# A change to a kernel

A Trainium2 kernel in raw Bass. Each change is traced through the code before it is run; then its result is given, and at the end why.

## The inputs

From the reference program:

~~~python
D_MODEL = 1024
BATCH = 1
SEQ = 1024
DEPTH = 2
CHUNK = 64
Q_BLOCK = 128
N_MIXERS = 2
BRANCH_WIDTH = D_MODEL
IN_WIDTH = 4 * BRANCH_WIDTH
SB_HEADS = 16
SB_HEAD_DIM = BRANCH_WIDTH // SB_HEADS
DIFF_HEADS = 8
DIFF_HEAD_DIM = BRANCH_WIDTH // (2 * DIFF_HEADS)
N_DIFF_LAYERS = DEPTH // N_MIXERS
ALIBI_MAX_EXP = 8.0
RMS_EPS = 1e-6
NEG_INF = -1e30
kernel_name = "hybrid_stickbreak_diffattn_adaln_trunk"
_drawn_inputs = setup_inputs
def setup_inputs(seed: int = 0) -> dict:
    key = jax.random.key(seed)
    ks = jax.random.split(key, 12)
    d = D_MODEL
    f = jnp.float32
    x = jax.random.normal(ks[0], (BATCH, SEQ, d), f)
    c = jax.random.normal(ks[1], (BATCH, d), f)
    w_ada = jax.random.normal(ks[2], (DEPTH, d, 3 * d), f) * (0.5 * d ** -0.5)
    b_ada = jax.random.normal(ks[3], (DEPTH, 3 * d), f) * 0.01
    g_pre = 1.0 + 0.1 * jax.random.normal(ks[4], (DEPTH, d), f)
    g_post = 1.0 + 0.1 * jax.random.normal(ks[5], (DEPTH, d), f)
    w_in = jax.random.normal(ks[6], (DEPTH, d, IN_WIDTH), f) * d ** -0.5
    w_out = jax.random.normal(ks[7], (DEPTH, BRANCH_WIDTH, d), f) * BRANCH_WIDTH ** -0.5
    diff_lambda = 0.1 * jax.random.normal(ks[8], (N_DIFF_LAYERS, 4, DIFF_HEAD_DIM), f)
    diff_subln = 1.0 + 0.1 * jax.random.normal(ks[9], (N_DIFF_LAYERS, 2 * DIFF_HEAD_DIM), f)
    return {"x": x, "c": c, "w_ada": w_ada, "b_ada": b_ada, "g_pre": g_pre, "g_post": g_post,
            "w_in": w_in, "w_out": w_out, "diff_lambda": diff_lambda, "diff_subln": diff_subln}
def setup_inputs(seed=0):
    import zlib
    import numpy as np
    out = dict(_drawn_inputs(seed))
    spreads = {}
    factors = {'b_ada': 3.234}
    for name, (base, spread) in spreads.items():
        noise = np.random.default_rng([zlib.crc32(name.encode()), seed]).standard_normal(out[name].shape)
        drawn = base * np.exp(spread * noise) if base else spread * noise
        out[name] = __import__('jax').numpy.asarray(drawn.astype(out[name].dtype))
    for name, factor in factors.items():
        out[name] = (out[name] * factor).astype(out[name].dtype)
    return out
~~~

## The kernel

This version passes the check below. Parts that the changes do not touch are left out, as marked.

~~~python
import math
import concourse.bass as bass
from concourse import mybir
F32 = mybir.dt.float32
F32R = mybir.dt.float32r
BF16 = mybir.dt.bfloat16
I32 = mybir.dt.int32
ALU = mybir.AluOpType
ACT = mybir.ActivationFunctionType
AX = mybir.AxisListType
P = 128
D = 1024
S = 1024
KT = D // P
NT = S // P
HALF = 512
PAIRS = D // P
HD = 64
GW = 2 * P
NG = NT // 2
# ... lines 21 to 24 left out
DEPTH = 2
CREDIT = 32
AHEAD = NT // 2
MULS = 3
GROUP = MULS * KT
KB = 1024
def done(n):
    return CREDIT + 1 + n
# ... lines 33 to 41 left out
def schedule(z, qk, v, lag):
    steps = range(len(z))
    def end(parts, group):
        return next(s for s in steps if parts[s][1] >= (group + 1) * GROUP)
    z_end = [end(z, half) for half in range(2)]
    u_end = [end(qk, g) for g in range(4)] + [end(v, half) for half in range(2)]
    split = [0, z_end[1] + lag, u_end[1] + lag, u_end[3] + lag]
    return ([[half for half in range(2) if z_end[half] == s] for s in steps],
            [[divmod(g, 2) for g in range(6) if u_end[g] == s] for s in steps],
            [[kind for kind in range(4) if split[kind] == s] for s in steps])
def trunk(nc, x, c, w_ada, b_ada, g_pre, g_post, w_in, w_out, diff_lambda, diff_subln, out):
    base = (nc.sbuf_base + 63) // 64 * 64
    placed = {}
    def sb(name, shape, dtype, kb):
        placed[name] = nc.alloc_sbuf_tensor_at(name, shape, dtype, offset=base + int(kb * KB))
        return placed[name]
# ... lines 58 to 112 left out
    proj = [Projection(nc, m, w_in[layer], "sd"[layer]) for layer in range(DEPTH)]
    prepare(nc, m, sb, x, c, w_ada, b_ada, g_pre, g_post, diff_lambda, diff_subln, proj[0])
    outp = [OutProjection(nc, m, sb, layer) for layer in range(DEPTH)]
    stick_breaking(nc, m, proj[0], outp[0], w_out[0], w_ada, gate_rows)
    project_out(nc, m, sb, 0, outp[0], x, x1, gate_rows, proj[1])
    differential(nc, m, proj[1], outp[1], w_out[1])
    project_out(nc, m, sb, 1, outp[1], x1, out, gate_rows, None)
def prepare(nc, m, sb, x, c, w_ada, b_ada, g_pre, g_post, diff_lambda, diff_subln, proj):
# ... lines 121 to 149 left out
    with nc.Block() as block:
# ... lines 151 to 176 left out
        def _(act):
            with nc.allow_non_contiguous_dma(reason="small vectors, feature on the partition"):
                act.dma_start(cond_in[:, :], c.rearrange("b (k p) -> p (b k)", p=P)).then_inc(small_in, 16)
                for layer in range(DEPTH):
                    act.dma_start(m["ada_cols"][:, layer, :],
                                  b_ada[layer, :].rearrange("(k p) -> p k", p=P)).then_inc(small_in, 16)
                    act.dma_start(m["g_cols"][:, layer, 0:KT],
                                  g_pre[layer, :].rearrange("(k p) -> p k", p=P)).then_inc(small_in, 16)
                    act.dma_start(m["g_cols"][:, layer, KT:2 * KT],
                                  g_post[layer, :].rearrange("(k p) -> p k", p=P)).then_inc(small_in, 16)
# ... lines 187 to 297 left out
class Modulation:
    def __init__(self, nc, m, layer, tag):
        self.nc, self.m, self.layer = nc, m, layer
# ... lines 301 to 304 left out
    def columns(self, k):
        return self.m["mul_col"][self.layer][:, k:k + 1], self.m["add_col"][self.layer][:, k:k + 1]
# ... lines 307 to 334 left out
class Projection:
# ... lines 336 to 345 left out
        for kind in range(2):
# ... lines 347 to 350 left out
        for kind in range(2):
            act.wait_ge(self.loaded[kind], 16)
            self.nc.scalar.activation(self.m["w_hi"][kind][:, :, :], self.m["w_raw"][kind][:, :, :],
                                      ACT.Copy).then_inc(self.hi_done, 1)
    def first_lo(self, dve):
        for kind in range(2):
            dve.wait_ge(self.hi_done, done(kind))
            self.nc.vector.tensor_tensor(self.m["w_lo"][kind][:, :, :], self.m["w_raw"][kind][:, :, :],
                                         self.m["w_hi"][kind][:, :, :].bitcast(F32),
                                         ALU.subtract).then_inc(self.lo_done, 1)
    def load(self, sp, pair, kind):
        s = kind % 2
        sp.wait_ge(self.group_done, done(8 * pair + 2 * (kind - 2) + 1))
        sp.dma_start(self.m["w_raw"][s][:, :, :],
                     self.w_in[:, bass.ds(kind * D + pair * P, P)].rearrange("(k p) f -> p k f", p=P)
                     ).then_inc(self.loaded[s], 16)
    def split_hi(self, act, pair, kind):
        s = kind % 2
        act.wait_ge(self.loaded[s], 32 * pair + 16 * (kind // 2) + 16)
        act.wait_ge(self.group_done, done(8 * pair + 2 * (kind - 2) + 1))
        self.nc.scalar.activation(self.m["w_hi"][s][:, :, :], self.m["w_raw"][s][:, :, :],
                                  ACT.Copy).then_inc(self.hi_done, 1)
    def split_lo(self, pool, pair, kind):
        s = kind % 2
        pool.wait_ge(self.hi_done, done(4 * pair + kind))
        self.nc.gpsimd.tensor_tensor(self.m["w_lo"][s][:, :, :], self.m["w_raw"][s][:, :, :],
                                     self.m["w_hi"][s][:, :, :].bitcast(F32), ALU.subtract).then_inc(self.lo_done, 1)
    def multiply(self, pe, pair, first, last, modulation=None):
        m, nc = self.m, self.nc
        for n in range(first, last):
# ... lines 381 to 386 stand in the diff
                    pe.wait_ge(self.hi_done, done(4 * pair + kind))
                    pe.wait_ge(self.lo_done, done(4 * pair + kind))
                if kind == 0:
# ... lines 390 to 396 stand in the diff
            mm = nc.tensor.matmul(self.bank[half][:, :], w[:, k, :], h[:, k, half * HALF:(half + 1) * HALF],
                                  start=(i == 0), stop=(i == GROUP - 1))
            if i == GROUP - 1:
                mm.then_inc(self.group_done, 1)
    def keep(self, engine, pair, kind, half, pack):
        if kind == 0:
            engine.wait_ge(pack.lo_done, done(4 * pair - 1))
            engine.wait_ge(pack.hi_done, done(6 * pair - 1))
            engine.wait_ge(pack.key_lo_done, done(2 * pair - 1))
        engine.wait_ge(self.group_done, done(8 * pair + 2 * kind + half))
        dst = (self.m["uq"], self.m["uk"], self.m["uv"])[kind][:, half * HALF:(half + 1) * HALF]
        if engine is self.nc.vector:
            ins = self.nc.vector.tensor_copy(dst, self.bank[half][:, :])
        else:
            ins = self.nc.scalar.activation(dst, self.bank[half][:, :], ACT.Copy)
        ins.then_inc(self.u_done, 1)
class Packing:
    def __init__(self, nc, m, tag):
        self.nc, self.m = nc, m
        self.hi_done = nc.alloc_semaphore(f"{tag}_pack_hi_done")
        self.lo_done = nc.alloc_semaphore(f"{tag}_pack_lo_done")
        self.key_lo_done = nc.alloc_semaphore(f"{tag}_key_lo_done")
    def rows(self, h):
        return slice(HD * h, HD * h + HD), slice(HD - HD * h, 2 * HD - HD * h)
    def hi(self, act, n):
        own, other = self.rows(n % 2)
        src = self.m["uq" if n < 2 else "uk"]
        dst = self.m["q" if n < 2 else "k_hi"][n % 2]
# ... lines 425 to 446 left out
class OutProjection:
    def __init__(self, nc, m, sb, layer):
        self.nc, self.m = nc, m
        self.parked = [sb(f"o{layer}_parked{t}", [P, D], F32, 96 + 4 * t) for t in range(AHEAD)]
        self.y_hi = [sb(f"o{layer}_ahead_hi{s}", [P, KT, P], F32R, 112 + 8 * s) for s in range(2)]
        self.y_lo = [sb(f"o{layer}_ahead_lo{s}", [P, KT, P], F32R, 116 - 8 * s) for s in range(2)]
        self.bank = m["pm"][6:8]
        def sem(name):
            return nc.alloc_semaphore(f"o{layer}_{name}")
        self.weights_in = [sem(f"w_loaded{k}") for k in range(KT // 2)]
        self.weights_hi_done, self.weights_lo_done = sem("w_hi_done"), sem("w_lo_done")
        self.hi_done, self.lo_done, self.product, self.kept = sem("hi_done"), sem("lo_done"), sem("product"), sem("kept")
    def load_weights(self, sp, w_out):
        for k in range(0, KT, 2):
            sp.dma_start(self.m["wo_raw"][:, k:k + 2, :], w_out[k * P:(k + 2) * P, :]
                         .rearrange("(k p) f -> p k f", p=P)).then_inc(self.weights_in[k // 2], 16)
    def weights_hi(self, act, k):
        act.wait_ge(self.weights_in[k // 2], 16)
        self.nc.scalar.activation(self.m["wo_hi"][:, k, :], self.m["wo_raw"][:, k, :],
                                  ACT.Copy).then_inc(self.weights_hi_done, 1)
    def weights_lo(self, engine, k):
        engine.wait_ge(self.weights_hi_done, k + 1)
        engine.tensor_tensor(self.m["wo_lo"][:, k, :], self.m["wo_raw"][:, k, :], self.m["wo_hi"][:, k, :].bitcast(F32),
                             ALU.subtract).then_inc(self.weights_lo_done, 1)
    def split_hi(self, act, t):
        if t >= 2:
            act.wait_ge(self.product, done(2 * (t - 2) + 1))
        self.nc.scalar.activation(self.y_hi[t % 2][:, :, :], self.m["y"][:, :, t * P:(t + 1) * P],
                                  ACT.Copy).then_inc(self.hi_done, 1)
    def split_lo(self, dve, t):
        dve.wait_ge(self.hi_done, done(t))
        self.nc.vector.tensor_tensor(self.y_lo[t % 2][:, :, :], self.m["y"][:, :, t * P:(t + 1) * P],
                                     self.y_hi[t % 2][:, :, :].bitcast(F32), ALU.subtract).then_inc(self.lo_done, 1)
    def multiply(self, pe, first, last, proj):
# ... lines 481 to 488 stand in the diff
                    pe.wait_ge(self.lo_done, done(t))
                if t == 0:
                    pe.wait_ge(proj.sz_done, done(2 * (PAIRS - 1) + h))
                else:
                    pe.wait_ge(self.kept, 2 * (t - 1) + h + 1)
            y, w = ((self.y_hi, "wo_hi"), (self.y_hi, "wo_lo"), (self.y_lo, "wo_hi"))[part]
            mm = self.nc.tensor.matmul(self.bank[h][:, :], y[t % 2][:, k, :],
                                       self.m[w][:, k, h * HALF:(h + 1) * HALF], start=(i == 0), stop=(i == GROUP - 1))
            if i == GROUP - 1:
                mm.then_inc(self.product, 1)
    def keep(self, act, t, h):
        act.wait_ge(self.product, done(2 * t + (h if t < AHEAD - 1 else 1)))
        self.nc.scalar.activation(self.parked[t][:, h * HALF:(h + 1) * HALF], self.bank[h][:, :],
                                  ACT.Copy).then_inc(self.kept, 1)
def ahead(multiplies):
    return [[divmod(g, 2) for g in range(2 * AHEAD) if f < (g + 1) * GROUP <= l] for f, l in multiplies]
def stick_breaking(nc, m, proj, outp, w_out, w_ada, gate_rows):
    TILES = 2 * NT
    ORDER = [(t // 2 % 2, t // 4 * 2 + t % 2) for t in range(TILES)]
    CH = [len(widths(i)) for _, i in ORDER]
    CAT = [sum(CH[:t]) for t in range(TILES)]
    NCH = sum(CH)
    NB = NCH + 2
    LAG = 2
    STEPS = TILES + LAG + 1
    GROUPS = 2 * NG
    L, T, O = m["pm"][0:3], m["pm"][3:5], m["pm"][5]
# ... lines 516 to 525 left out
    MULTIPLY = shares(AHEAD * 2 * GROUP, [0] * 12 + [1] * (STEPS - 12))
# ... lines 527 to 531 left out
    o_done, part_done, y_done = sem("o_done"), sem("part_done"), sem("y_done")
# ... lines 533 to 539 left out
    modulation = Modulation(nc, m, 0, "s")
# ... lines 541 to 545 left out
    with nc.Block() as block:
        @block.sync
        def _(sp):
            for kind in range(2, 4):
                proj.load(sp, 0, kind)
            def ada(p, i):
                layer, at = (1, (3 * p + i) * P) if i < 3 else (0, 2 * D + p * P)
                sp.wait_ge(ada_summed, done(ADA * p + i - 1))
                sp.dma_start(m["ada_piece"][:, :, :], w_ada[layer, :, bass.ds(at, P)]
                             .rearrange("(k p) f -> p k f", p=P)).then_inc(ada_in, 16)
            with sp.Fori(0, PAIRS - 1) as p:
# ... lines 557 to 564 left out
            for i in range(2):
                ada(PAIRS - 1, i)
            sp.wait_ge(proj.group_done, done(8 * PAIRS - 1))
            outp.load_weights(sp, w_out)
            for i in range(2, ADA):
                ada(PAIRS - 1, i)
# ... lines 571 to 575 left out
        def _(pe):
            for q in (outp.product, proj.group_done, logits, turned, o_done, ada_done):
# ... lines 578 to 605 left out
            def values(p, g):
                h, gg = g % 2, g // 2
                pe.wait_ge(lo_done, done(NB * p + 2 + CAT[2 * g + 1] + CH[2 * g + 1] - 1))
                pe.wait_ge(summed, done(GROUPS * p + g - 1))
# ... lines 610 to 636 left out
            def pair(p, project):
                for s in range(STEPS):
# ... lines 639 to 643 left out
                    if not project:
                        outp.multiply(pe, MULTIPLY[s][0], sum(MULTIPLY[s]) // 2, proj)
# ... lines 646 to 650 left out
                    if not project:
                        outp.multiply(pe, sum(MULTIPLY[s]) // 2, MULTIPLY[s][1], proj)
            proj.multiply(pe, 0, 0, 6 * GROUP, modulation)
            with pe.Fori(0, PAIRS - 1) as p:
                pair(p, True)
            pair(PAIRS - 1, False)
# ... lines 657 to 659 left out
        def _(act):
            for q in (outp.hi_done, pack.hi_done, gates, hi_done, part_done, zsig):
# ... lines 662 to 674 left out
            def weights_hi(p, t):
                i = ORDER[t][1]
                for n, (k0, w) in enumerate(widths(i)):
                    b = 2 + CAT[t] + n
                    act.wait_ge(turned, done(NB * p + b))
                    if n == 0:
                        act.wait_ge(o_done, done(GROUPS * p + t // 2 - 1))
# ... lines 682 to 685 left out
            def other_part(p, g):
                h = g % 2
                own, other = slice(HD * h, HD * h + HD), slice(HD - HD * h, 2 * HD - HD * h)
                act.wait_ge(o_done, done(GROUPS * p + g))
                act.wait_ge(y_done, done(GROUPS * p + g - 1))
# ... lines 691 to 696 left out
            def values_hi(p):
                for b in range(2):
                    act.wait_ge(turned, done(NB * p + b))
                    act.wait_ge(o_done, done(GROUPS * p - 1))
# ... lines 701 to 710 left out
            def pair(p, project):
                for s in range(STEPS):
                    for t in () if project else AHEAD_AT[s]:
                        act.wait_ge(y_done, done(GROUPS * p + 2 * (t // 2) + 1))
                        outp.split_hi(act, t)
                    if s < TILES:
                        sigmoids(p, s)
                    if project:
                        for kind in SPLIT_AT[s]:
                            proj.split_hi(act, p + 1, kind)
                    if s == 1:
                        values_hi(p)
                    if s >= 4 and s % 2 == 0:
                        other_part(p, s // 2 - 2)
                    if LAG <= s < TILES + LAG:
                        weights_hi(p, s - LAG)
                    if s >= TILES and project:
                        for n in ((0, 1, 2, 3), (4, 5), ())[s - TILES]:
                            pack_hi(p + 1, n)
                    for half in Z_AT[s]:
                        z_gate(p, half)
                    for t, h in () if project else ahead(MULTIPLY)[s]:
                        outp.keep(act, t, h)
                    for k in () if project else range(*OUT[s]):
                        outp.weights_hi(act, k)
            modulation.scalar(act)
            for kind in range(2):
                proj.split_hi(act, 0, 2 + kind)
                for n in range(2):
                    pack_hi(0, 2 * kind + n)
            for n in range(4, 6):
                pack_hi(0, n)
# ... lines 743 to 748 stand in the diff
                      ada_kept, ada_summed, y_done):
                dve.sem_inc(q, CREDIT)
            for r in range(2):
                nc.vector.memset(m["stick"][r][:, S:S + 1], 1.0).then_inc(one_set, 1)
            modulation.vector(dve)
            def scan(p, t):
                i = ORDER[t][1]
                at = S - P * (i + 1)
                dve.wait_ge(gates, done(NCH * p + CAT[t] + CH[t] - 1))
                dve.wait_ge(weighted, done(TILES * p + t - 2))
                keep = m["b"][t % 2][:, at:S][:, ::-1]
                nc.vector.tensor_tensor_scan(m["stick"][t % 2][:, at:S][:, ::-1], keep, keep, 1.0, ALU.mult,
                                             ALU.bypass).then_inc(scanned, 1)
            def weights_lo(p, t):
                i = ORDER[t][1]
                for n, (k0, w) in enumerate(widths(i)):
                    b = 2 + CAT[t] + n
                    dve.wait_ge(hi_done, done(NB * p + b))
                    c0 = (t % 2) * P
                    js = slice(k0 // P, (k0 + w) // P)
                    nc.vector.tensor_tensor(m["wt_lo"][:, js, c0:c0 + P],
                                            T[b % 2][:, 0:w].rearrange("p (j q) -> p j q", q=P),
                                            m["wt_hi"][:, js, c0:c0 + P].bitcast(F32),
                                            ALU.subtract).then_inc(lo_done, 1)
            def add_parts(p, g):
                h, gg = g % 2, g // 2
                own = slice(HD * h, HD * h + HD)
                dve.wait_ge(part_done, done(GROUPS * p + g))
# ... lines 777 to 784 left out
                dve.wait_ge(summed, done(GROUPS * p + g))
                y = m["y"][own, :, :].rearrange("r k t -> r (k t)")[:, bass.ds(p * S + gg * GW, GW)]
                nc.vector.tensor_tensor(y, m["o_part"][own, :], y, ALU.mult).then_inc(y_done, 1)
# ... lines 788 to 797 left out
            def finish_ada():
# ... lines 799 to 806 left out
                dve.wait_ge(ada_kept, done(ADA * PAIRS - 1))
# ... lines 808 to 810 left out
                for layer in range(DEPTH):
                    cols = slice((3 * layer + 2) * KT, (3 * layer + 3) * KT)
                    link(tt(m["gate_col"][:, layer * KT:(layer + 1) * KT], ada[:, cols], g[:, layer, KT:2 * KT],
                            ALU.mult))
                dve.wait_ge(gate_turned, 1)
                dve.wait_ge(y_done, done(GROUPS * PAIRS - 1))
# ... lines 817 to 830 left out
            def pair(p, project):
                for s in range(STEPS):
                    for t in () if project else AHEAD_AT[s]:
                        outp.split_lo(dve, t)
                    if s >= 4 and s % 2 == 0:
                        add_parts(p, s // 2 - 2)
                    if LAG <= s < TILES + LAG:
                        weights_lo(p, s - LAG)
                    if s < TILES:
                        scan(p, s)
                    if s % 4 == 3 and s // 4 < ADA:
                        sum_ada(p, s // 4)
                    for half in Z_AT[s]:
                        z_gate(p, half)
                    if s == 1:
                        values_lo(p)
                    if project:
                        if s >= TILES:
                            for n in ((0, 1, 2), (3,), ())[s - TILES]:
                                pack.lo(dve, p + 1, n)
                        for kind, half in U_AT[s]:
                            keep_u(p + 1, kind, half)
                    for k in () if project else range(*OUT[s]):
                        if k % 2 == 0:
                            outp.weights_lo(dve, k)
            for kind in range(2):
                for half in range(2):
                    keep_u(0, kind, half)
            for n in range(4):
                pack.lo(dve, 0, n)
            for half in range(2):
                keep_u(0, 2, half)
# ... lines 863 to 868 stand in the diff
            for q in (weighted, ada_scaled):
                pool.sem_inc(q, CREDIT)
            pool.wait_ge(one_set, 2)
            def weigh(p, t):
                i = ORDER[t][1]
                at = S - P * (i + 1)
                pool.wait_ge(scanned, done(TILES * p + t))
                a = m["a"][ring(t)]
                nc.gpsimd.tensor_tensor(a[:, at:S], a[:, at:S], m["stick"][t % 2][:, at + 1:S + 1],
                                        ALU.mult).then_inc(weighted, 1)
            def scale_ada(p, i):
                pool.wait_ge(ada_in, 16 * (ADA * p + i) + 16)
                cond = m["cond"][:, :].rearrange("p (k o) -> p k o", o=1).broadcast_to([P, KT, P])
                nc.gpsimd.tensor_tensor(m["ada_piece"][:, :, :], m["ada_piece"][:, :, :], cond,
                                        ALU.mult).then_inc(ada_scaled, 1)
            def pair(p, project):
                for s in range(STEPS):
                    if s < TILES:
                        weigh(p, s)
                    for kind in SPLIT_AT[s] if project else ():
                        proj.split_lo(pool, p + 1, kind)
                    if s % 4 == 1 and s // 4 < ADA:
                        scale_ada(p, s // 4)
                    for k in () if project else range(*OUT[s]):
                        if k % 2:
                            outp.weights_lo(pool, k)
            modulation.gpsimd(pool)
            for kind in range(2, 4):
                proj.split_lo(pool, 0, kind)
            with pool.Fori(0, PAIRS - 1) as p:
                pair(p, True)
            pair(PAIRS - 1, False)
def differential(nc, m, proj, outp, w_out):
# ... lines 902 to 920 left out
    MULTIPLY = shares(AHEAD * 2 * GROUP, [0] * 7 + [1] * (STEPS - 7))
# ... lines 922 to 928 left out
    log_done, rs_done, normed, y_done = sem("log_done"), sem("rs_done"), sem("normed"), sem("y_done")
# ... lines 930 to 933 left out
    modulation = Modulation(nc, m, 1, "d")
# ... lines 935 to 944 left out
    with nc.Block() as block:
        @block.sync
        def _(sp):
            for kind in range(2, 4):
                proj.load(sp, 0, kind)
            with sp.Fori(0, PAIRS - 1) as p:
                for kind in range(4):
                    proj.load(sp, p + 1, kind)
            sp.wait_ge(proj.group_done, done(8 * PAIRS - 1))
            outp.load_weights(sp, w_out)
        @block.tensor
        def _(pe):
            for q in (outp.product, proj.group_done, logits, turned, o_done, sum_done):
# ... lines 958 to 979 left out
            def values(p, g):
                pe.wait_ge(lo_done, done(NB * p + 2 + BAT[2 * g + 1] + BCH[2 * g + 1] - 1))
                pe.wait_ge(log_done, done(NG * p + g - 1))
                tiles = 2 * g + 2
                for j in range(tiles):
                    c0 = P if j == tiles - 1 else 0
                    for i, (v, w) in enumerate(((0, "wt_hi"), (0, "wt_lo"), (1, "wt_hi"))):
                        mm = nc.tensor.matmul(O[:, c0:GW], m["v"][v][:, j, :], m[w][:, j, c0:GW],
                                              start=(j == 0 and i == 0), stop=(j == tiles - 1 and i == MULS - 1))
                mm.then_inc(o_done, 1)
            def sum_squares(p, g):
                pe.wait_ge(o_squared, done(NG * p + g))
                pe.wait_ge(o_kept, done(NG * p + g))
# ... lines 993 to 1007 left out
            def pair(p, project):
                for s in range(STEPS):
# ... lines 1010 to 1014 left out
                    if not project:
                        outp.multiply(pe, MULTIPLY[s][0], sum(MULTIPLY[s]) // 2, proj)
# ... lines 1017 to 1023 left out
                    if not project:
                        outp.multiply(pe, sum(MULTIPLY[s]) // 2, MULTIPLY[s][1], proj)
                    if s >= 4 and s % 2 == 0:
                        sum_squares(p, s // 2 - 2)
            proj.multiply(pe, 0, 0, 6 * GROUP, modulation)
            with pe.Fori(0, PAIRS - 1) as p:
                pair(p, True)
            pair(PAIRS - 1, False)
        @block.scalar
        def _(act):
            for q in (outp.hi_done, pack.hi_done, expd, hi_done, o_kept, o_squared, log_done, rs_done, zsig, b_scaled,
# ... lines 1035 to 1054 left out
            def weights_hi(p, t):
                for n, (k0, w) in enumerate(widths(t)):
                    b = 2 + BAT[t] + n
                    act.wait_ge(turned, done(NB * p + b))
                    if n == 0:
                        act.wait_ge(o_done, done(NG * p + t // 2 - 1))
# ... lines 1061 to 1064 left out
            def keep_output(p, g):
                act.wait_ge(o_done, done(NG * p + g))
                act.wait_ge(sum_done, done(NG * p + g - 2))
                if g == 0:
                    act.wait_ge(z_gated, done(p))
                else:
                    act.wait_ge(y_done, done(NG * p + g - 2))
                nc.scalar.activation(m["sub_sq"][g % 2][:, :], O[:, 0:GW], ACT.Square).then_inc(o_squared, 1)
                nc.scalar.activation(m["sub_o"][g % 2][:, :], O[:, 0:GW], ACT.Copy).then_inc(o_kept, 1)
            def inverse_root(p, g):
                act.wait_ge(sum_done, done(NG * p + g))
                nc.scalar.activation(m["sub_rs"][0][:, :], O[:, GW:2 * GW], ACT.Ln, scale=1.0 / P,
                                     bias=m["eps"][:, 0:1]).then_inc(log_done, 1)
                act.wait_ge(log_done, done(NG * p + g))
                act.wait_ge(normed, done(NG * p + g - 1))
                nc.scalar.activation(m["sub_rs"][1][:, :], m["sub_rs"][0][:, :], ACT.Exp,
                                     scale=-0.5).then_inc(rs_done, 1)
            def z_gate(p):
                y = m["y"][:, :, :].rearrange("r k t -> r (k t)")[:, bass.ds(p * S, S)]
                act.wait_ge(proj.sz_done, done(2 * p + 1))
                act.wait_ge(y_done, done(NG * p - 1))
                nc.scalar.activation(m["z_sig"][:, :], y, ACT.Sigmoid).then_inc(zsig, 1)
                act.preload_act_table_set("natural_log_exp_and_others")
            def values_hi(p):
                for b in range(2):
                    act.wait_ge(turned, done(NB * p + b))
                    act.wait_ge(o_done, done(NG * p - 1))
# ... lines 1092 to 1099 left out
            def pair(p, project):
                for s in range(STEPS):
                    for t in () if project else AHEAD_AT[s]:
                        act.wait_ge(y_done, done(NG * p + t // 2))
                        outp.split_hi(act, t)
                    if s >= 5 and s % 2 == 1:
                        inverse_root(p, (s - 5) // 2)
                    if 1 <= s <= NT:
                        scale_second(p, s - 1)
                    if s < NT:
                        exponentials(p, s)
                    if project:
                        for kind in SPLIT_AT[s]:
                            proj.split_hi(act, p + 1, kind)
                    if s == 1:
                        values_hi(p)
                    if s == EARLY:
                        z_gate(p)
                    if s >= 4 and s % 2 == 0:
                        keep_output(p, s // 2 - 2)
                    if LAG <= s < NT + LAG:
                        weights_hi(p, s - LAG)
                    if s >= NT and project:
                        for n in ((0, 1, 2, 3), (4, 5), ())[s - NT]:
                            pack_hi(p + 1, n)
                    for kind, half in U_AT[s] if project else ():
                        keep_u(p + 1, kind, half)
                    for t, h in () if project else ahead(MULTIPLY)[s]:
# ... lines 1128 to 1133 stand in the diff
                for half in range(2):
                    keep_u(0, kind, half)
                proj.split_hi(act, 0, 2 + kind)
                for n in range(2):
                    pack_hi(0, 2 * kind + n)
            for n in range(4, 6):
                pack_hi(0, n)
            for half in range(2):
                keep_u(0, 2, half)
            with act.Fori(0, PAIRS - 1) as p:
                pair(p, True)
            pair(PAIRS - 1, False)
        @block.vector
        def _(dve):
            for q in (outp.lo_done, proj.sz_done, z_gated, pack.lo_done, pack.key_lo_done, biased, negmax, inverse, inverse_lam,
                      weighted, lo_done, halved):
                dve.sem_inc(q, CREDIT)
            modulation.vector(dve)
            slope8 = 8.0 * 2.0 ** (-8.0 / PAIRS)
            dve.wait_ge(dist_done, 1)
            nc.vector.tensor_scalar(m["bias"][:, :], dist[:, :], -slope8, None, ALU.mult).then_inc(table, 1)
            nc.vector.tensor_scalar(m["b"][1][:, :], dist[:, :], slope8, None, ALU.mult).then_inc(table, 1)
            dve.wait_ge(table, 2)
            nc.vector.tensor_tensor(m["bias"][:, :], m["bias"][:, :], m["b"][1][:, :], ALU.min).then_inc(table, 1)
            dve.wait_ge(table, 3)
            nc.vector.memset(m["bias"][0:CHUNK, S - CHUNK:S], NEG).then_inc(table, 1)
            dve.wait_ge(table, 4)
            def add_bias(p, t):
# ... lines 1162 to 1224 left out
                                            ALU.subtract).then_inc(lo_done, 1)
            def pair(p, project):
                for s in range(STEPS):
                    for t in () if project else AHEAD_AT[s]:
                        outp.split_lo(dve, t)
                    if 1 <= s <= NT:
                        invert(p, s - 1)
                    if s < NT:
                        add_bias(p, s)
                    if 1 <= s <= NT:
                        combine(p, s - 1)
                    for half in Z_AT[s]:
                        keep_z(p, half)
                    if s == 1:
                        values_lo(p)
                    if s == EARLY + 1:
                        z_gate(p)
                    if LAG <= s < NT + LAG:
                        weights_lo(p, s - LAG)
                    if project:
                        if s >= NT:
                            for n in ((0, 1), (2, 3), ())[s - NT]:
                                pack.lo(dve, p + 1, n)
                    for k in () if project else range(*OUT[s]):
                        if k % 2 == 0:
                            outp.weights_lo(dve, k)
            for n in range(4):
                pack.lo(dve, 0, n)
# ... lines 1253 to 1258 stand in the diff
                pool.sem_inc(q, CREDIT)
            nc.gpsimd.iota(dist[:, :], pattern=[[-1, S]], base=S - P, channel_multiplier=1).then_inc(dist_done, 1)
            def norm_output(p, g):
                o = m["sub_o"][g % 2][:, :]
                pool.wait_ge(rs_done, done(NG * p + g))
                pool.wait_ge(o_kept, done(NG * p + g))
                nc.gpsimd.tensor_tensor(o, o, m["sub_rs"][1][:, :], ALU.mult).then_inc(normed, 1)
                pool.wait_ge(normed, done(NG * p + g))
                if g == 0:
                    pool.wait_ge(z_gated, done(p))
                y = m["y"][:, :, :].rearrange("r k t -> r (k t)")[:, bass.ds(p * S + g * GW, GW)]
                nc.gpsimd.tensor_tensor(y, o, y, ALU.mult).then_inc(y_done, 1)
            def pair(p, project):
                for s in range(STEPS):
                    for kind in SPLIT_AT[s] if project else ():
                        proj.split_lo(pool, p + 1, kind)
                    if s >= 5 and s % 2 == 1:
                        norm_output(p, (s - 5) // 2)
                    for k in () if project else range(*OUT[s]):
                        if k % 2:
                            outp.weights_lo(pool, k)
                norm_output(p, NG - 1)
            modulation.gpsimd(pool)
            for kind in range(2, 4):
                proj.split_lo(pool, 0, kind)
            with pool.Fori(0, PAIRS - 1) as p:
                pair(p, True)
            pair(PAIRS - 1, False)
def project_out(nc, m, sb, layer, outp, source, target, gate_rows, next_proj):
# ... lines 1288 to 1295 stand in the diff
    xn = [sb(f"o{layer}_xn{s}", [P, D], F32, 148 + 4 * s) for s in range(2)]
    st = m["stat"]
    bank = m["pm"][0:4]
    T = [m["pm"][4:6], m["pm"][6:8]]
    gate_in = sem("gate_loaded")
    loaded = [sem(f"x_loaded{s}") for s in range(2)]
    stored = [sem(f"stored{s}") for s in range(2)]
    hi_done, lo_done, product = outp.hi_done, outp.lo_done, outp.product
    squares, summed, mean_done, root_done, rstd_done = (sem("squares"), sem("summed"), sem("mean_done"),
                                                        sem("root_done"), sem("rstd_done"))
    scaled, added = sem("scaled"), sem("added")
    if next_proj:
        squares2, mean2, root2, rstd2 = sem("next_squares"), sem("next_mean"), sem("next_root"), sem("next_rstd")
        scaled2, turned, left_kept, right_kept = sem("next_scaled"), sem("turned"), sem("left_kept"), sem("right_kept")
    SQ, SUM, MEAN, ROOT, RSTD, SQ2, MEAN2, ROOT2, RSTD2 = 0, 2, 3, 4, 5, 6, 7, 8, 9
    def col(n, at):
        return st[:, 16 * (n % 2) + at:16 * (n % 2) + at + 1]
    def tokens(n):
        return (n // 2 + (AHEAD if n % 2 else 0)) * P
    def raw(n, h):
        if n % 2 == 0:
            return outp.parked[n // 2][:, h * HALF:(h + 1) * HALF]
        return bank[2 * (n // 2 % 2) + h][:, :]
    def rows(n):
        return slice(tokens(n), tokens(n) + P)
    with nc.Block() as block:
        @block.sync
        def _(sp):
            sp.dma_start(gate[:, :], gate_rows[layer:layer + 1, :].broadcast_to([P, D])).then_inc(gate_in, 16)
# ... lines 1325 to 1336 left out
        def _(act):
            if next_proj:
                act.sem_inc(next_proj.hi_done, CREDIT)
            def split(j):
                t = AHEAD + j
                if j >= 2:
                    act.wait_ge(product, done(2 * (t - 2) + 1))
                nc.scalar.activation(y_hi[j % 2][:, :, :], m["y"][:, :, t * P:(t + 1) * P], ACT.Copy).then_inc(hi_done, 1)
            def finish(n):
                if n >= 2:
                    act.wait_ge(stored[n % 2], 16 * (n // 2))
                    if next_proj:
                        act.wait_ge(scaled2, n - 1)
                for h in range(2):
                    if n % 2:
                        act.wait_ge(product, done(2 * (AHEAD + n // 2) + h))
                    nc.scalar.activation(res[n % 2][:, h * HALF:(h + 1) * HALF], raw(n, h), ACT.Square,
                                         accum_out=col(n, SQ + h)).then_inc(squares, 1)
                act.wait_ge(mean_done, n + 1)
                nc.scalar.activation(col(n, ROOT), col(n, MEAN), ACT.Sqrt).then_inc(root_done, 1)
            def renormalise(n):
                if not next_proj:
                    return
                act.wait_ge(added, n + 1)
                if n >= 2:
                    act.wait_ge(turned, n - 1)
                nc.scalar.activation(xn[n % 2][:, :], res[n % 2][:, :], ACT.Square,
                                     accum_out=col(n, SQ2)).then_inc(squares2, 1)
                act.wait_ge(mean2, n + 1)
                nc.scalar.activation(col(n, ROOT2), col(n, MEAN2), ACT.Sqrt).then_inc(root2, 1)
            def keep_left(n):
                if not next_proj:
                    return
# ... lines 1370 to 1377 stand in the diff
                finish(2 * j + 1)
                if j + 2 < FRESH:
                    split(j + 2)
                if j + 1 < FRESH:
                    finish(2 * j + 2)
                renormalise(2 * j + 1)
                keep_left(2 * j)
                if j + 1 < FRESH:
                    renormalise(2 * j + 2)
                keep_left(2 * j + 1)
            if next_proj:
                next_proj.first_hi(act)
        @block.vector
        def _(dve):
            if next_proj:
                dve.sem_inc(next_proj.lo_done, CREDIT)
            def split(j):
                t = AHEAD + j
                dve.wait_ge(hi_done, done(t))
                nc.vector.tensor_tensor(y_lo[j % 2][:, :, :], m["y"][:, :, t * P:(t + 1) * P],
                                        y_hi[j % 2][:, :, :].bitcast(F32), ALU.subtract).then_inc(lo_done, 1)
            def finish(n):
                dve.wait_ge(squares, 2 * n + 2)
                nc.vector.tensor_tensor(col(n, SUM), col(n, SQ), col(n, SQ + 1), ALU.add).then_inc(summed, 1)
                dve.wait_ge(summed, n + 1)
                nc.vector.tensor_scalar(col(n, MEAN), col(n, SUM), 1.0 / D, EPS, ALU.mult,
                                        ALU.add).then_inc(mean_done, 1)
                dve.wait_ge(root_done, n + 1)
                nc.vector.reciprocal(col(n, RSTD), col(n, ROOT)).then_inc(rstd_done, 1)
                dve.wait_ge(rstd_done, n + 1)
                for h in range(2):
                    cols = slice(h * HALF, (h + 1) * HALF)
                    nc.vector.scalar_tensor_tensor(out=res[n % 2][:, cols], in0=raw(n, h), scalar=col(n, RSTD),
                                                   in1=gate[:, cols], op0=ALU.mult, op1=ALU.mult).then_inc(scaled, 1)
            def renormalise(n):
                if not next_proj:
                    return
                dve.wait_ge(squares2, n + 1)
                nc.vector.tensor_scalar(col(n, MEAN2), col(n, SQ2), 1.0 / D, EPS, ALU.mult, ALU.add).then_inc(mean2, 1)
                dve.wait_ge(root2, n + 1)
                nc.vector.reciprocal(col(n, RSTD2), col(n, ROOT2)).then_inc(rstd2, 1)
                dve.wait_ge(rstd2, n + 1)
                nc.vector.tensor_scalar(xn[n % 2][:, :], res[n % 2][:, :], col(n, RSTD2), None,
                                        ALU.mult).then_inc(scaled2, 1)
            def keep_right(n):
                if not next_proj:
                    return
# ... lines 1425 to 1432 stand in the diff
            for j in range(FRESH):
                finish(2 * j + 1)
                if j + 2 < FRESH:
                    split(j + 2)
                if j + 1 < FRESH:
                    finish(2 * j + 2)
                renormalise(2 * j + 1)
                keep_right(2 * j)
                if j + 1 < FRESH:
                    renormalise(2 * j + 2)
                keep_right(2 * j + 1)
            if next_proj:
                next_proj.first_lo(dve)
        @block.gpsimd
        def _(pool):
            for n in range(NT):
                pool.wait_ge(scaled, 2 * n + 2)
                pool.wait_ge(loaded[n % 2], 16 * (n // 2) + 16)
                nc.gpsimd.tensor_tensor(res[n % 2][:, :], res[n % 2][:, :], xt[n % 2][:, :], ALU.add).then_inc(added, 1)
        @block.tensor
        def _(pe):
            def multiply(j):
                pe.wait_ge(lo_done, done(AHEAD + j))
                for h in range(2):
                    if j >= 2:
                        pe.wait_ge(scaled, 2 * (2 * (j - 2) + 1) + h + 1)
                    for k in range(KT):
                        for i, (y, w) in enumerate(((y_hi, "wo_hi"), (y_hi, "wo_lo"), (y_lo, "wo_hi"))):
                            mm = nc.tensor.matmul(bank[2 * (j % 2) + h][:, :], y[j % 2][:, k, :],
                                                  m[w][:, k, h * HALF:(h + 1) * HALF],
                                                  start=(k == 0 and i == 0), stop=(k == KT - 1 and i == MULS - 1))
# ... lines 1464 to 1498 left out
~~~

## The check

Each version is built for the chip and then run in the instruction-level simulator with its race detector on. The run must end, and the outputs must be finite and agree with the reference within bounds. A version can fail by a data race, a semaphore race, a deadlock, NaN or inf, wrong values, a read of memory that it has not written, or a refusal by the build. The simulator fills memory that was never written with NaN and refuses most reads of bytes that still belong to an earlier tile.

## Change 1, to the kernel above

~~~diff
--- before.py
+++ after.py
@@ -381,6 +381,10 @@
             group, i = divmod(n, GROUP)
             kind, half = divmod(group, 2)
             k, part = divmod(i, MULS)
+            if modulation and kind == 0:
+                k, j = divmod(n, 2 * MULS)
+                half, part = divmod(j, MULS)
+                i = k * MULS + part
             s = kind % 2
             if i == 0:
                 if half == 0:
@@ -390,7 +394,7 @@
                     pe.wait_ge(self.sz_done, done(2 * (pair - 1) + half))
                 else:
                     pe.wait_ge(self.u_done, done(6 * pair + 2 * (kind - 1) + half))
-            if modulation and group == 0 and part == 0:
+            if modulation and kind == 0 and part == 0:
                 modulation.ready(pe, k)
             w = (m["w_hi"], m["w_hi"], m["w_lo"])[part][s]
             h = (m["h_hi"], m["h_lo"], m["h_hi"])[part]
@@ -481,8 +485,10 @@
         for n in range(first, last):
             group, i = divmod(n, GROUP)
             t, h = divmod(group, 2)
-            k, part = divmod(i, MULS)
+            k, part = (i // 2, (0, 2)[i % 2]) if i < 2 * KT else (i - 2 * KT, 1)
             if n == 0:
+                pe.wait_ge(self.weights_hi_done, KT)
+            if n == 2 * KT:
                 pe.wait_ge(self.weights_lo_done, KT)
             if i == 0:
                 if h == 0:
@@ -743,6 +749,7 @@
             with act.Fori(0, PAIRS - 1) as p:
                 pair(p, True)
             pair(PAIRS - 1, False)
+            outp.split_hi(act, AHEAD)
         @block.vector
         def _(dve):
             for q in (outp.lo_done, proj.u_done, proj.sz_done, pack.lo_done, pack.key_lo_done, scanned, lo_done, summed,
@@ -863,6 +870,7 @@
             with dve.Fori(0, PAIRS - 1) as p:
                 pair(p, True)
             pair(PAIRS - 1, False)
+            outp.split_lo(dve, AHEAD)
             finish_ada()
         @block.gpsimd
         def _(pool):
@@ -1128,6 +1136,8 @@
                         outp.keep(act, t, h)
                     for k in () if project else range(*OUT[s]):
                         outp.weights_hi(act, k)
+                if not project:
+                    outp.split_hi(act, AHEAD)
                 inverse_root(p, NG - 1)
             modulation.scalar(act)
             for kind in range(2):
@@ -1253,6 +1263,7 @@
             with dve.Fori(0, PAIRS - 1) as p:
                 pair(p, True)
             pair(PAIRS - 1, False)
+            outp.split_lo(dve, AHEAD)
         @block.gpsimd
         def _(pool):
             for q in (normed, y_done):
@@ -1288,8 +1299,8 @@
     def sem(name):
         return nc.alloc_semaphore(f"o{layer}_{name}")
     FRESH = NT - AHEAD
-    y_hi = [sb(f"o{layer}_y_hi{s}", [P, KT, P], F32R, 112 + 4 * s) for s in range(2)]
-    y_lo = [sb(f"o{layer}_y_lo{s}", [P, KT, P], F32R, 120 + 4 * s) for s in range(2)]
+    y_hi = [outp.y_hi[0], sb(f"o{layer}_y_hi", [P, KT, P], F32R, 120)]
+    y_lo = [outp.y_lo[0], sb(f"o{layer}_y_lo", [P, KT, P], F32R, 124)]
     xt = [sb(f"o{layer}_x{s}", [P, D], F32, 128 + 4 * s) for s in range(2)]
     res = [sb(f"o{layer}_res{s}", [P, D], F32, 136 + 4 * s) for s in range(2)]
     gate = sb(f"o{layer}_gate", [P, D], F32, 144)
@@ -1370,8 +1381,7 @@
                 act.wait_ge(turned, n + 1)
                 t4 = T[n % 2][0][:, :].rearrange("p (k t) -> p k t", t=P)
                 nc.scalar.activation(m["y"][:, 0:4, rows(n)], t4, ACT.Copy).then_inc(left_kept, 1)
-            for j in range(2):
-                split(j)
+            split(1)
             finish(0)
             renormalise(0)
             for j in range(FRESH):
@@ -1425,8 +1435,7 @@
                 dve.wait_ge(turned, n + 1)
                 t4 = T[n % 2][1][:, :].rearrange("p (k t) -> p k t", t=P)
                 nc.vector.tensor_copy(m["y"][:, 4:8, rows(n)], t4).then_inc(right_kept, 1)
-            for j in range(2):
-                split(j)
+            split(1)
             dve.wait_ge(gate_in, 16)
             finish(0)
             renormalise(0)
~~~

### Trace

1. Hunks in order.
 - `Projection.multiply`: with `modulation` and `kind == 0`, indices `k, half, part, i` are reordered so both halves advance together. Touches `bank[0]`, `bank[1]` and `modulation.ready`.
 - `OutProjection.multiply`: `k, part` become parts 0/2 for 16 matmuls, then part 1 for 8. The `weights_hi_done` wait is at n = 0, and `weights_lo_done` moves to n = 16.
 - `stick_breaking`: the scalar queue gains `split_hi(act, AHEAD)` and the vector queue `split_lo(dve, AHEAD)`, on `y_hi[0]`, `y_lo[0]`, `hi_done`, `lo_done`, `product`.
 - `differential`: the same two, with the scalar one placed before `inverse_root(p, NG - 1)`.
 - `project_out`: slot 0 of `y_hi`, `y_lo` is borrowed from `outp`, slot 1 moves to 120 and 124 KiB; `split(0)` disappears from both queues.

2. Does the interleaved projection keep its groups whole? n runs 0..47 for kind 0.
 - n = 0 gives k 0, half 0, part 0, i 0. n = 3 gives half 1, i 0. n = 25 gives k 4, half 0, part 1, i 13. n = 44 gives half 0, i 23, and n = 47 gives half 1, i 23.
 - So each half sees i = 0..23 once, starts at 0, and increments `group_done` in the old order, half 0 first.
 - Two groups are open at once. The Trainium skill's PSUM page says a second starting matmul clears the bits of its own 2 KiB bank. `bank[half][:, :]` receives HALF = 512 fp32 columns, a full bank, so the halves cannot share one. Closed.
 - `ready(pe, k)` now runs twice per k. Its body is left out, but a call follows `part == 0` before either half uses tile k.

3. Does the output multiply still cover every product, and are the weights ready?
 - i = 0 gives (0, 0), i = 1 gives (0, 2), i = 15 gives (7, 2), i = 16 gives (0, 1), i = 23 gives (7, 1). That is 24 distinct pairs.
 - Parts 0 and 2 use `wo_hi`, covered by `weights_hi_done >= KT` (8 increments from `act`). Part 1 uses `wo_lo`, first at n = 16, where the wait for 8 stands. Later groups follow on the same queue. The operand `y_lo` is covered by `lo_done` at i = 0. Correct on all trips.

4. Memory of the reused slot: `ahead_hi0` is 112..116 KiB, `ahead_lo0` 116..120, `ahead_hi1` 120..124, `ahead_lo1` 108..112. `parked` spans 96..112, so it misses slot 0. The new `o{layer}_y_hi` at 120 and `o{layer}_y_lo` at 124 stop at 128, where `xt` begins. Slot 0 keeps the tile across the two blocks under the same tensor objects.

5. Can `split_hi(act, 4)` overwrite `y_hi[0]` while t = 2 is being multiplied? `if t >= 2` gives a wait on `product` for done(2·2+1) = 38, i.e. six groups: t = 2's second half has finished. `split_lo` waits `hi_done` for done(4) = 37, which comes after it. Both are closed. In `project_out`, `multiply(0)` waits `lo_done` for done(4), now supplied early, and `split(1)` waits `hi_done` for done(5); the counts stay continuous.

6. In `stick_breaking`, is y for t = 4 complete when `act` reads it? Tokens 512..639 lie in gg = 2, written by groups g = 4 and 5.
 - The new call carries no `y_done` wait. The queue's last `other_part` is at s = 18, g = 7, with `act.wait_ge(y_done, done(GROUPS * p + g - 1))`, that is done(56+6). That count includes groups 4 and 5 of pair 7 and everything earlier.
 - The read is ordered, and `split_lo` inherits it through `hi_done`. No fault here, and `split_lo` delays `finish_ada` only behind events that do not depend on it in the printed lines.

7. The same question in `differential`. Here GW = 256 and NG = 4, so tokens 512..639 belong to g = 2. For pair 7 that group is written by gpsimd: `nc.gpsimd.tensor_tensor(y, o, y, ALU.mult).then_inc(y_done, 1)` over columns 7·1024 + 512 .. +767, which is y[:, 7, 512:768].
 - The new read is `m["y"][:, :, 512:640]`, including k = 7. It needs `y_done` at done(28+2).
 - Waits on `y_done` ahead of it on `act`: `done(NG * p + t // 2)` with t at most 3 gives done(29); `keep_output(p, 3)` gives `done(NG * p + g - 2)` = done(29); `z_gate` gives done(27). None reaches done(30).

8. Could another semaphore carry the order?
 - STEPS is 11, by the three-entry tuple indexed `s - NT`. Scalar `inverse_root(p, 2)` is at s = 9 and waits `normed` only for done(29); it then issues the Exp that releases `rs_done` for g = 2. Gpsimd's `norm_output(p, 2)` starts only after that, with two further multiplies.
 - Between there and the new read, `act` runs the rest of s = 9, where `weights_hi(p, 7)` waits `turned` and `o_done`, and s = 10: `keep_output(p, 3)` waits `o_done`, `sum_done`, `y_done` done(29), and any `outp.keep` waits `product` up to done(7).
 - `values(p, 3)` on the tensor engine waits `log_done` for g = 2, which is the Ln, not gpsimd's product. `product` for t = 3 waits `hi_done`, `lo_done`, `kept` and weights; t = 3 needs only g = 1.
 - The wait that would cover more, `act.wait_ge(normed, done(NG * p + g - 1))` with g = 3, sits in `inverse_root(p, NG - 1)`, issued after the new read. `normed` would mark only the first gpsimd multiply anyway.
 - Could a weights increment help? Gpsimd `weights_lo` must finish before the first lo matmul, long before s = 9's product is needed; OUT is left out, yet a placement after `norm_output(p, 2)` would make t = 0's products wait on step 9 work.

9. So the scalar copy into `y_hi[0]` reads y[:, 7, 512:640] with no order against gpsimd's in-place write of the same bytes. The vector `split_lo` of t = 4 waits only `hi_done` and shares the gap. The old `split(0)` in `project_out` stood in the next block, after this one had ended. If the read came early, it would take the ungated-by-output value, finite but wrong.

10. Weighing: the reordered matmuls, slot reuse and the stick-breaking copy hold. The fault is the missing order on `y_done` for g = 2 of the last pair in `differential`. It is missing on every schedule, so a race detector is expected to report it before any output is compared; wrong values are the second possibility. Left-out lines on the tensor queue are the only doubt.

Verdict before the run: it fails with a data race (chance of passing: 6 in 100).

### Result

The version failed with a data race.

~~~text
RaceCondition: Single-core race (core 0)
READ(y_55) without proper synchronization with prior op WRITE(y_55) which is Pool instruction #321, but this READ is only synchronized with Pool instructions through #319.
Prior Instruction I-7166 :  PL TensorTensor wait:S[d_normed]>=63 out=[dt.float32@y_55_set+7680:[[8192, 128], [1, 256]]] in=[dt.float32@sub_o0_66_set:[[256, 128], [1, 256]], dt.float32@y_55_set+7680:[[8192, 128], [1, 256]]] op=AluOpType.mult  update:S[d_y_done]++1
Current Instruction I-6354 : ACT Activation wait:S[o1_product]>=38 out=[dt.float32r@o1_ahead_hi0_523_set:[[1024, 128], [1, 1024]]] in=[dt.float32@y_55_set+512:[[8192, 128], [1024, 8], [1, 128]], 0, 1, 0] func=ActivationFunctionType.Copy  update:S[o1_hi_done]++1
~~~

## Trying a fix

Steps 7 to 9 found this fault. `d_normed>=63` is done(30), pair 7 and g = 2, and the Pool write begins at y column 7680 = 7·1024 + 512. The Activation read has only `o1_product>=38`; the missing wait is `y_done` at done(30).

~~~diff
--- before.py
+++ after.py
@@ -1138,4 +1138,5 @@
                         outp.weights_hi(act, k)
                 if not project:
+                    act.wait_ge(y_done, done(NG * p + AHEAD // 2))
                     outp.split_hi(act, AHEAD)
                 inverse_root(p, NG - 1)
~~~

With NG = 4, p = 7 and AHEAD = 4 the wait asks for 63, reached when gpsimd finishes g = 2; `split_lo` inherits the order through `hi_done`. A deadlock is unlikely: `inverse_root(p, 2)` already stands ahead on the scalar queue, and gpsimd needs g = 3 only after that product. The later `y_done` increment follows on the same queue. The remaining risk is a second fault in the reused slot or the reordered products. Chance of passing: 90 in 100.

The patched version passed the check.

The run confirms the missing order: with `y_done` awaited at 63, the detector is quiet and the outputs agree, though the patched version was not run on a chip. The wait cures the fault, and done(30) is the lowest `y_done` count that covers the write. As it stands in the scalar queue, the final `inverse_root(p, NG - 1)` now also comes behind gpsimd's g = 2 product.

## Why change 1 failed

A read must be ordered after the last write of its bytes; a wait for the destination slot need not give that order. The rule comes from the message, the counts from the code. Before the change the block's end ordered `split(0)` after these writes.

A run of the failing version on a chip can give wrong values: the Trainium skill's architecture page calls unsynchronised access a real hazard. Not run on a chip.

The trace in hindsight. Steps 7 to 9 decided it: they tied the columns to group g = 2 and found only done(29) waited where done(30) was needed. Step 1 is loose where it says that slot 1 "moves to 120 and 124 KiB": only `y_hi[1]` moves (from 116), and `y_lo[1]` already stood at 124. Step 8's dismissal of weights increments rested on `OUT`, which is left out, and its step count of 11 was inferred from a three-entry tuple; the message settles that no other edge covered Pool #321. Step 10 is wrong to call the left-out lines on the tensor queue the only doubt, since step 8 had also leaned on `OUT`. Step 6's clearance of the `stick_breaking` copy agrees with the code and with the run, since the patched version leaves that copy without a `y_done` wait of its own.

To carry over. When a read is hoisted out of a later block into the block that still produces its data, check that the read is ordered after the last write of those bytes, by a wait on its own queue or through other semaphores, and not only after its destination slot is free. Here that order is the `y_done` count of group 2 of the last pair.
